# A change to a kernel

A Trainium2 kernel in Tile. Each change is traced through the code before it is run; then its result is given, and at the end why.

## The inputs

From the reference program:

~~~python
D_MODEL = 1024
BATCH = 1
SEQ = 256
DEPTH = 2
N_MIXERS = 2
N_CONV_LAYERS = (DEPTH + 1) // 2
N_MLA_LAYERS = DEPTH // 2
N_DENSE_LAYERS = (DEPTH + 1) // 2
N_MOE_LAYERS = DEPTH // 2
CONV_WIDTH = 3
N_HEADS = 8
QK_NOPE_DIM = 128
QK_ROPE_DIM = 64
QK_HEAD_DIM = QK_NOPE_DIM + QK_ROPE_DIM
V_HEAD_DIM = 128
Q_LORA_RANK = 384
KV_LORA_RANK = 256
ROPE_THETA = 10000.0
Q_BLOCK = 128
D_FF_DENSE = 2816
N_EXPERTS = 8
TOP_K = 2
D_FF_EXPERT = 2048
EPS = 1e-6
DEPTH_2 = 1
HEAD_DIM = 64
A_Q_HEADS = 8
A_KV_HEADS = 2
A_GROUP = A_Q_HEADS // A_KV_HEADS
B_HEADS = 4
B_V_DIM = 2 * HEAD_DIM
A_Q = A_Q_HEADS * HEAD_DIM
A_KV = A_KV_HEADS * HEAD_DIM
B_QK = B_HEADS * 2 * HEAD_DIM
B_V = B_HEADS * B_V_DIM
MIX_WIDTH = A_Q + B_V
IN_WIDTH = A_Q + 2 * A_KV + 2 * B_QK + B_V
D_FF = 4 * D_MODEL
GRID_W = 64
REL_BUCKETS = 32
REL_MAX_DIST = 128
_drawn_inputs = setup_inputs
def setup_inputs(seed=0):
    out = dict(first_inputs(seed))
    for name, value in second_inputs(seed + 1).items():
        if name != "x":
            out[name + "_2"] = value
    return out
def setup_inputs(seed=0):
    import zlib
    import numpy as np
    out = dict(_drawn_inputs(seed))
    spreads = {}
    factors = {'mla_q_a_norm': 8.0,
     'mla_kv_a_norm': 5.695,
     'mla_q_norm': 8.0,
     'mla_k_norm': 7.214,
     'a_q_norm_g_2': 8.0,
     'a_k_norm_g_2': 8.0,
     'b_k_norm_g_2': 10.461,
     'lambda_q1_2': 8.717,
     'lambda_k2_2': 24.414,
     'b_q_norm_g_2': 2.696,
     'b_subln_g_2': 5.709,
     'mlp_norm_g_2': 2.717}
    for name, (base, spread) in spreads.items():
        noise = np.random.default_rng([zlib.crc32(name.encode()), seed]).standard_normal(out[name].shape)
        drawn = base * np.exp(spread * noise) if base else spread * noise
        out[name] = __import__('jax').numpy.asarray(drawn.astype(out[name].dtype))
    for name, factor in factors.items():
        out[name] = (out[name] * factor).astype(out[name].dtype)
    return out
~~~

## The kernel

This version passes the check below. Parts that the changes do not touch are left out, as marked.

~~~python
import math
from contextlib import ExitStack, contextmanager
import numpy as np
import concourse.bass as bass
import concourse.tile as tile
from concourse import mybir
from concourse._compat import with_exitstack
F32 = mybir.dt.float32
F32R = mybir.dt.float32r
BF16 = mybir.dt.bfloat16
I32 = mybir.dt.int32
AF = mybir.ActivationFunctionType
OP = mybir.AluOpType
AX = mybir.AxisListType
P = 128
T = 256
D = 1024
KD = D // P
EPS = 1e-6
NEG = float(np.finfo(np.float32).min)
H, NOPE, ROPE, QK, DV = 8, 128, 64, 192, 128
QL, KL = 384, 256
FF = 2816
E, FE = 8, 2048
FF2 = 4096
LAMBDA_INIT = 0.8 - 0.6 * math.exp(-0.3 * 0)
RAW_BUFS = 8
UNIT_BUFS = 4
AHEAD = 1
MORE_BUFS = 2
IN_ORDER = (512, 0, 768, 1280, 256, 1024, 1536, 1792, 2048)
OUT_AT = (11, 12, 13)
OUT_ORDER = (0, 512, 256, 768)
@with_exitstack
def block_kernel(ctx: ExitStack, tc: tile.TileContext, i, out):
    nc = tc.nc
    const = ctx.enter_context(tc.tile_pool(name="const", bufs=1))
    small = ctx.enter_context(tc.tile_pool(name="small", bufs=2))
    raws = ctx.enter_context(tc.tile_pool(name="raws", bufs=RAW_BUFS))
    units = ctx.enter_context(tc.tile_pool(name="units", bufs=UNIT_BUFS))
    acts = ctx.enter_context(tc.tile_pool(name="acts", bufs=2))
    hts = ctx.enter_context(tc.tile_pool(name="hts", bufs=2))
    psum = ctx.enter_context(tc.tile_pool(name="psum", bufs=8, space=bass.MemoryType.PSUM))
    dram = ctx.enter_context(tc.tile_pool(name="dram", bufs=1, space=bass.MemoryType.DRAM))
    def bank(name="bank"):
        return psum.tile([P, 512], F32, tag="b", name=name)
    def mm(o, lhsT, rhs, start, stop):
        return nc.tensor.matmul(o, lhsT, rhs, start=start, stop=stop)
    def blocks(n, width=P):
        return [slice(k * width, (k + 1) * width) for k in range(n)]
    x = const.tile([P, 2, D], F32, name="x")
    for ns in blocks(2, 512):
        nc.sync.dma_start(x[:, 0, ns], i["x"][0, :P, ns])
    def row_bcast(pool, src, n, name, queue=nc.scalar, **kw):
        t = pool.tile([P, n], F32, name=name, **kw)
        queue.dma_start(t, bass.AP(tensor=src.tensor, offset=src.offset, ap=[[0, P], [1, n]]))
        return t
    gain_rows = iter([i["norm_mix"][0], i["norm_ffn"][0], i["norm_mix"][1], i["norm_ffn"][1],
                      i["attn_norm_g_2"][0], i["mlp_norm_g_2"][0]])
    def next_gain(queue=nc.scalar):
        src = next(gain_rows, None)
        return None if src is None else row_bcast(acts, src, D, "gain", queue, bufs=1)
    gain = [next_gain(nc.sync)]
    nc.sync.dma_start(x[:, 1], i["x"][0, P:, :])
    @contextmanager
    def behind(*instructions):
        with ExitStack() as stack:
            for ins in instructions:
                stack.enter_context(tc.issue_after(ins.ins))
            yield
    fence, halves = [], []
    more, turn = [], [0]
    def load(src, a, b):
        pool = raws
        if more:
            pool = more[0] if turn[0] % (RAW_BUFS + MORE_BUFS) >= RAW_BUFS else raws
            turn[0] += 1
        t = pool.tile([P, 2048], F32, tag="raw", name="raw")
        v = t[:, : a * b].rearrange("p (a b) -> p a b", a=a)
        nc.sync.dma_start(v, src.rearrange("(a p) b -> p a b", p=P))
        return v
    def split(v):
        a, b = v.shape[1], v.shape[2]
        hi = units.tile([P, 1024], F32R, tag="hi", name="w_hi")
        lo = units.tile([P, 1024], F32R, tag="lo", name="w_lo")
        hv = hi[:, : a * b].rearrange("p (a b) -> p a b", a=a)
        lv = lo[:, : a * b].rearrange("p (a b) -> p a b", a=a)
        with behind(*fence):
            halves[:] = [nc.scalar.copy(hv, v),
                         nc.vector.tensor_tensor(lv, v, hv.bitcast(F32), op=OP.subtract)]
        return hv, lv
    def rows_of(w, order=None):
        for c in order or range(0, w.shape[0], 256):
            v = load(w[c : c + 256, :], 2, D)
            for k in range(2):
                yield split(v[:, k : k + 1])
    def columns_of(w):
        for c in range(0, w.shape[1], 256):
            v = load(w[:, c : c + 256], KD, 256)
            for fs in blocks(2):
                yield split(v[:, :, fs])
    def widths(n):
        return [min(512, n - c) // P for c in range(0, n, 512)]
    def up_and_down(ups, w_down):
        upper = [columns_of(w) for w in ups]
        lower = rows_of(w_down)
        behind = 0
        for n in widths(w_down.shape[0]):
            for _ in range(0, n, 2):
                for u in upper:
                    yield next(u)
                    yield next(u)
            for _ in range(behind):
                yield next(lower)
            behind = n
        yield from lower
    def weight_parts():
        w = i["conv_w_in"][0]
        upper = [columns_of(w[:, g * D : (g + 1) * D]) for g in (1, 2, 0)]
        for _ in range(0, KD, 2):
            for u in upper:
                yield next(u)
                yield next(u)
        yield from rows_of(i["conv_w_out"][0])
        yield from up_and_down((i["ffn_w_gate"][0], i["ffn_w_up"][0]), i["ffn_w_down"][0])
        w = i["mla_w_down"][0]
        for c in range(0, D, 256):
            v = load(w[c : c + 256, :], 2, QL + KL + ROPE)
            for k in range(2):
                yield split(v[:, k : k + 1])
        for p, (qs, ks) in enumerate(zip(blocks(4, 384), blocks(4, 512))):
            vq = load(i["mla_w_uq"][0][:, qs], 3, 384)
            if p % 2 == 0:
                vkv = load(i["mla_w_ukv"][0][:, ks.start : ks.start + 1024], 2, 1024)
            yield split(vq[:, 0:2])
            yield split(vq[:, 2:3])
            yield split(vkv[:, :, blocks(2, 512)[p % 2]])
        yield from rows_of(i["mla_w_o"][0])
        more.append(raws2)
        lower = None
        for e in range(E):
            for cs in blocks(FE // 512, 512):
                for n in ("gate", "up"):
                    for rs in blocks(2, 512):
                        v = load(i[f"moe_w_{n}"][0][e][rs, cs], 4, 512)
                        for k in range(0, 4, 2):
                            yield split(v[:, k : k + 2])
                if lower is not None:
                    for _ in range(4):
                        yield next(lower)
                if cs.start == 0:
                    lower = rows_of(i["moe_w_down"][0][e])
        more.clear()
        yield from lower
        w = i["w_in_2"][0]
        for c in IN_ORDER:
            v = load(w[:, c : c + 256], KD, 256)
            for k in range(0, KD, 4):
                yield split(v[:, k : k + 4])
        yield from rows_of(i["w_out_2"][0], OUT_ORDER)
        yield from up_and_down((i["w_up_2"][0],), i["w_down_2"][0])
    stream = weight_parts()
    ready = []
    def get():
        while len(ready) <= AHEAD:
            ready.append(next(stream, None))
        return ready.pop(0)
    def hilo(hi, lo, src, scale=None):
        if scale is None:
            nc.scalar.copy(hi, src)
            nc.vector.tensor_tensor(lo, src, hi.bitcast(F32), op=OP.subtract)
        else:
            nc.scalar.activation(hi, src, AF.Copy, scale=scale)
            nc.vector.scalar_tensor_tensor(lo, src, scale, hi.bitcast(F32), op0=OP.mult, op1=OP.subtract)
    def mm3(o, a_hi, a_lo, w_hi, w_lo, start, stop):
        mm(o, a_hi, w_hi, start, False)
        mm(o, a_lo, w_hi, False, False)
        mm(o, a_hi, w_lo, False, stop)
    def proj_T(h, fresh=False):
        o = bank().rearrange("p (f t) -> p f t", f=2)
        for f in range(2):
            hi, lo = get()
            late, early = ((hi, h[1]), (lo, h[0])) if fresh and f == 0 else ((lo, h[0]), (hi, h[1]))
            for k in range(KD):
                mm(o[:, f], hi[:, k], h[0][:, k], k == 0, False)
            for k in range(KD):
                mm(o[:, f], early[0][:, k], early[1][:, k], False, False)
            for k in range(KD):
                mm(o[:, f], late[0][:, k], late[1][:, k], False, k == KD - 1)
        return o
    def new_acc():
        return [[bank("acc") for _ in range(2)] for _ in range(2)]
    def down(acc, parts, first=False, last=False):
        def one(t, n, a, k, w, start, stop):
            ts, ns = slice(t * P, (t + 1) * P), slice(n * 512, (n + 1) * 512)
            mm3(acc[t][n], a[0][:, k, ts], a[1][:, k, ts], w[0][:, 0, ns], w[1][:, 0, ns], start, stop)
        plain = parts[:-2] if last else parts
        for a, k in plain:
            w = get()
            for t in range(2):
                for n in range(2):
                    one(t, n, a, k, w, first, False)
            first = False
        if last:
            ws = [get() for _ in range(2)]
            for t in range(2):
                for n in range(2):
                    for (a, k), w in zip(parts[-2:], ws):
                        one(t, n, a, k, w, False, w is ws[1])
    ident = const.tile([P, P], F32, name="ident")
    nc.gpsimd.memset(ident, 1.0)
    nc.gpsimd.affine_select(ident, ident, pattern=[[-1, P]], base=0, channel_multiplier=1,
                            compare_op=OP.is_equal, fill=0.0)
    mhalf = const.tile([P, 32], F32, name="mhalf")
    nc.vector.memset(mhalf, -0.5)
    warm = const.tile([P, 1], F32, name="warm")
    nc.scalar.activation(warm, mhalf[:, 0:1], AF.Square)
    cols = const.tile([P, 64], F32, name="cols")
    col_of = {}
    def turn_rows(rows, r, n):
        b = bank()
        nc.tensor.transpose(b[:, :n], rows, ident[:n, :n])
        nc.vector.tensor_copy(cols[:, r : r + n], b[:, :n])
    def columns(pool):
        rows = pool.tile([10, P], F32, name="rows")
# ... lines 226 to 243 left out
    def col(name):
        r0, n = col_of[name]
        return cols[:, r0 : r0 + n]
    def power(ms, m):
        rs = small.tile([P, 32], F32, name="rs")
        nc.gpsimd.tensor_tensor(rs[:, :m], ms, mhalf[:, :m], op=OP.pow)
        return rs[:, :m]
    def norm(acc=None):
        hi = hts.tile([P, KD, T], F32R, tag="hT_hi", name="hT_hi")
        lo = hts.tile([P, KD, T], F32R, tag="hT_lo", name="hT_lo")
        xn = acts.tile([P, 2, D], F32, tag="xn", name="xn", bufs=1)
        g = gain[0]
        los = []
        def statistics(t, before=()):
            ss = small.tile([P, 2], F32, name="ss")
            for n, ns in enumerate(blocks(2, 512)):
                last = []
                if acc is not None:
                    last = [nc.vector.tensor_tensor(x[:, t, ns], x[:, t, ns], acc[t][n], op=OP.add)]
                nc.scalar.activation(xn[:, t, ns], x[:, t, ns], AF.Square, accum_out=ss[:, n : n + 1])
            ms = small.tile([P, 1], F32, name="ms")
            with behind(*before):
                nc.vector.tensor_scalar(ms, ss[:, 0:1], ss[:, 1:2], 1.0 / D, op0=OP.add, op1=OP.mult)
                mean = nc.vector.tensor_scalar(ms, ms, EPS, None, op0=OP.add)
            return power(ms, 1), last, mean
# ... lines 269 to 283 left out
        def remainders(order, last):
            with behind(*last):
                for j in order:
                    lv, v, hv, copy = los[j]
                    sub = nc.vector.tensor_tensor(lv, v, hv.bitcast(F32), op=OP.subtract)
            return [copy, sub]
# ... lines 290 to 306 left out
    def transposed(src, n, g):
        hi = hts.tile([P, n, T], F32R, tag="hT_hi", name="hT_hi")
        lo = hts.tile([P, n, T], F32R, tag="hT_lo", name="hT_lo")
        for k0 in range(0, n, 2):
            v = bank().rearrange("p (k t) -> p k t", k=2)
            m = min(2, n - k0)
            for k in range(k0, k0 + m):
                for t, ts in enumerate(blocks(2)):
                    nc.tensor.transpose(v[:, k - k0, ts], src[:, t, k * P : (k + 1) * P], ident)
            for k in range(k0, k0 + m):
                hilo(hi[:, k], lo[:, k], v[:, k - k0], g[:, k : k + 1])
        return hi, lo
    mla_tab = const.tile([P, 2, 4, 64], F32, name="mla_tab")
    axial_tab = const.tile([P, 2, 4, 64], F32, name="axial_tab")
    causal = const.tile([P, 384], F32, name="causal")
    lam = const.tile([P, 2], F32, name="lam")
    nlam = const.tile([P, 1], F32, name="nlam")
    wide_d = dram.tile([P, 4, 512], F32, name="wide_d")
    def mla_tables(pool):
        invf = row_bcast(pool, i["c_invf"], 32, "invf")
        posi = pool.tile([P, 2], I32, name="posi")
# ... lines 328 to 331 left out
        posf = pool.tile([P, 2], F32, name="posf")
        nc.vector.tensor_copy(posf, posi)
        angles = pool.tile([P, 2, 2, 32], F32, name="angles")
# ... lines 335 to 337 left out
        turns = pool.tile([P, 2, 32], F32, name="turns")
        whole = pool.tile([P, 2, 32], I32, name="whole")
# ... lines 340 to 347 left out
        over = pool.tile([P, 2, 32], F32, name="over")
# ... lines 349 to 357 left out
        sines = pool.tile([P, 2, 2, 32], F32, name="sines")
        nc.scalar.activation(sines, angles, AF.Sin)
        sin, cos = sines[:, 0], sines[:, 1]
        nsin = pool.tile([P, 2, 32], F32, name="nsin")
# ... lines 362 to 371 left out
    def axial_tables(pool):
        axcs = pool.tile([P, 2, 2, 64], F32, name="axcs")
# ... lines 374 to 385 left out
    def bias_rows(pool):
        rb = pool.tile([32, 4], F32, name="rb")
        nc.scalar.dma_start(rb, i["rel_bias_2"])
        onehot = pool.tile([32, 512], F32, name="onehot")
        nc.scalar.dma_start(onehot, i["c_bucket"])
        yield
        wide = pool.tile([4, 512], F32, name="wide")
        b = bank()
        mm(b[:4], rb, onehot, True, True)
        nc.vector.tensor_copy(wide, b[:4])
        nc.scalar.dma_start(wide_d.rearrange("p h c -> h p c"), wide[:, None, :].to_broadcast([4, P, 512]))
    def lambda_sums(pool):
        lams = [row_bcast(pool, i[f"lambda_{n}_2"][0], 64, f"lam_{n}") for n in ("q1", "k1", "q2", "k2")]
        yield
        lj = pool.tile([P, 64], F32, name="lj")
        for s in range(2):
            nc.vector.scalar_tensor_tensor(lj, lams[2 * s], 1.0, lams[2 * s + 1], op0=OP.mult, op1=OP.mult,
                                           accum_out=lam[:, s : s + 1])
    def negated_lambda():
        nc.scalar.activation(lam, lam, AF.Exp)
        nc.vector.tensor_tensor(nlam, lam[:, 1:2], lam[:, 0:1], op=OP.subtract)
        nc.vector.tensor_scalar(nlam, nlam, -LAMBDA_INIT, None, op0=OP.add)
    with tc.tile_pool(name="conv", bufs=2) as cp:
        rows = cp.tile([24, P], F32, name="rows", bufs=1)
# ... lines 410 to 413 left out
        y = [hts.tile([P, KD, T], F32R, tag=f"hT_{s}", name=f"y_{s}") for s in ("hi", "lo")]
        for f0 in range(0, KD, 2):
            pc = proj_T(h, f0 == 0)
            c_sb = cp.tile([P, 2, T], F32, name="c_sb")
            nc.scalar.copy(c_sb, pc)
            pu = proj_T(h)
            v = cp.tile([P, 2, T + 2], F32, name="v")
            nc.vector.memset(v[:, :, 0:2], 0.0)
            nc.vector.tensor_tensor(v[:, :, 2:], c_sb, pu, op=OP.mult)
            cv = cp.tile([P, 2, T], F32, name="cv")
# ... lines 424 to 430 left out
            yv = cp.tile([P, 2, T], F32, name="yv")
            nc.vector.tensor_tensor(yv, cv, pb, op=OP.mult)
            hilo(y[0][:, f0 : f0 + 2], y[1][:, f0 : f0 + 2], yv)
        acc = new_acc()
        down(acc, [(y, k) for k in range(KD)], True, True)
    def ffn(n_ff, make):
        acc, waiting = None, []
        sizes = widths(n_ff)
        for n, size in enumerate(sizes + [0]):
            made = [make() for _ in range(size // 2)]
            if n:
                acc = acc or new_acc()
                down(acc, waiting, n == 1, n == len(sizes))
            waiting = [(a, k) for a in made for k in range(2)]
        return acc
    def new_parts(pool, shape):
        return [pool.tile(shape, F32R, name=f"a_{s}") for s in ("hi", "lo")]
    h, _ = norm(acc)
    with tc.tile_pool(name="parts0", bufs=4) as parts, tc.tile_pool(name="tables", bufs=1) as tp:
        tables = [make(tp) for make in (columns, mla_tables, axial_tables, bias_rows, lambda_sums)]
        made = []
        def gated():
            pg = proj_T(h, not made)
            sg = acts.tile([P, 2, T], F32, tag="sg", name="sg")
# ... lines 455 to 459 left out
            with behind(silu, prod):
                for n, table in enumerate(tables):
                    if len(made) in (n + 1, 10):
                        next(table, None)
            made.append(a)
            return a
        acc = ffn(FF, gated)
    wider = ExitStack()
    raws2 = wider.enter_context(tc.tile_pool(name="raws2", bufs=MORE_BUFS))
    h, _ = norm(acc)
    with tc.tile_pool(name="mla", bufs=1) as mp, tc.tile_pool(name="heads", bufs=2) as hp:
        acc = new_acc()
        cut = ((0, QL), (QL, KL + ROPE))
        for k in range(0, KD, 2):
# ... lines 474 to 480 left out
        room = acts.tile([P, 2, D], F32, tag="xn", name="room", bufs=1)
        cq, ckv, junk = room[:, :, :QL], room[:, :, QL : QL + KL], room[:, :, QL + KL :]
        ss = mp.tile([P, 4], F32, name="ss4")
        ms = mp.tile([P, 4], F32, name="ms4")
        kr = mp.tile([P, 2, ROPE], F32, name="kr")
        ssr = mp.tile([P, 2], F32, name="ssr")
        for t in range(2):
            nc.scalar.activation(cq[:, t], acc[t][0][:, :QL], AF.Square, accum_out=ss[:, 2 * t : 2 * t + 1])
            squared = nc.scalar.activation(ckv[:, t], acc[t][1][:, :KL], AF.Square,
                                           accum_out=ss[:, 2 * t + 1 : 2 * t + 2])
            nc.vector.tensor_scalar(ms[:, 2 * t : 2 * t + 1], ss[:, 2 * t : 2 * t + 1], 1.0 / QL, EPS,
                                    op0=OP.mult, op1=OP.add)
            nc.vector.tensor_scalar(ms[:, 2 * t + 1 : 2 * t + 2], ss[:, 2 * t + 1 : 2 * t + 2], 1.0 / KL, EPS,
                                    op0=OP.mult, op1=OP.add)
            rs = power(ms[:, 2 * t : 2 * t + 2], 2)
            nc.vector.tensor_scalar(cq[:, t], acc[t][0][:, :QL], rs[:, 0:1], None, op0=OP.mult)
            scaled = nc.vector.tensor_scalar(ckv[:, t], acc[t][1][:, :KL], rs[:, 1:2], None, op0=OP.mult)
            nc.scalar.copy(kr[:, t], acc[t][1][:, KL : KL + ROPE])
        fence[:] = [squared, scaled]
        cqT = transposed(cq, 3, col("qa"))
        ckvT = transposed(ckv, 2, col("kva"))
        for t in range(2):
            nc.scalar.activation(junk[:, t, :ROPE], kr[:, t], AF.Square, accum_out=ssr[:, t : t + 1])
        nc.vector.tensor_scalar(ssr, ssr, 1.0 / QK, EPS, op0=OP.mult, op1=OP.add)
        def rotate(dst, src, tab, n, tmp):
            a, b = (v[:, None, :].to_broadcast([P, n, 64]) for v in tab)
            nc.vector.tensor_tensor(tmp, src, a, op=OP.mult)
            nc.vector.tensor_tensor(dst[:, :, 0:32], src[:, :, 32:64], b[:, :, 0:32], op=OP.mult)
            nc.vector.tensor_tensor(dst[:, :, 32:64], src[:, :, 0:32], b[:, :, 32:64], op=OP.mult)
            nc.gpsimd.tensor_tensor(dst, dst, tmp, op=OP.add)
        kr1 = mp.tile([P, 2, 1, ROPE], F32, name="kr1")
        krt = mp.tile([P, 1, ROPE], F32, name="krt")
        for t in range(2):
            rotate(kr1[:, t], kr[:, t, None, :], (mla_tab[:, t, 2], mla_tab[:, t, 3]), 1, krt)
        oT = [hts.tile([P, H, T], F32R, tag=f"hT_{s}", name=f"o_{s}") for s in ("hi", "lo")]
        def two_heads(p):
            wa, wb, wc = get(), get(), get()
            bq, bkv = [bank() for _ in range(2)], [bank() for _ in range(2)]
            for t, ts in enumerate(blocks(2)):
                for k in range(3):
                    w = (wa[0][:, k], wa[1][:, k]) if k < 2 else (wb[0][:, 0], wb[1][:, 0])
                    mm3(bq[t][:, :384], cqT[0][:, k, ts], cqT[1][:, k, ts], *w, k == 0, k == 2)
                for k in range(2):
                    mm3(bkv[t], ckvT[0][:, k, ts], ckvT[1][:, k, ts], wc[0][:, k], wc[1][:, k], k == 0, k == 1)
            qv = [b[:, :384].rearrange("p (h d) -> p h d", h=2) for b in bq]
            kv = [b.rearrange("p (h d) -> p h d", h=2) for b in bkv]
            ss = hp.tile([P, 8], F32, name="ss8")
            junk = hp.tile([P, QK], F32, name="junk", bufs=1)
            for t in range(2):
                for hh in range(2):
                    c = 2 * t + hh
                    nc.scalar.activation(junk, qv[t][:, hh], AF.Square, accum_out=ss[:, c : c + 1])
                    nc.scalar.activation(junk[:, :NOPE], kv[t][:, hh, :NOPE], AF.Square, accum_out=ss[:, 4 + c : 5 + c])
            yield
            nc.vector.tensor_scalar(ss[:, 0:4], ss[:, 0:4], QK * EPS, None, op0=OP.add)
            for t in range(2):
                cs = slice(4 + 2 * t, 6 + 2 * t)
                nc.vector.tensor_scalar(ss[:, cs], ss[:, cs], 1.0 / QK, ssr[:, t : t + 1], op0=OP.mult, op1=OP.add)
            r = hp.tile([P, 8], F32, name="r8")
            nc.gpsimd.tensor_tensor(r, ss, mhalf[:, :8], op=OP.pow)
            q_sb = hp.tile([P, 2, 384], F32, name="q_sb")
            k_sb = room[:, p % 2, : 2 * 384].rearrange("p (t c) -> p t c", t=2)
            tmp = room[:, p % 2, 2 * 384 :].rearrange("p (t h d) -> p t h d", t=2, h=2)
            v_sb = acts.tile([P, 512], F32, tag="sg", name="v_sb").rearrange("p (t h d) -> p t h d", t=2, h=2)
            for t in range(2):
                nope = [s[:, t, :256].rearrange("p (h d) -> p h d", h=2) for s in (q_sb, k_sb)]
                rope = [s[:, t, 256:].rearrange("p (h d) -> p h d", h=2) for s in (q_sb, k_sb)]
                nc.scalar.copy(nope[0], qv[t][:, :, :NOPE])
                rotate(rope[0], qv[t][:, :, NOPE:], (mla_tab[:, t, 0], mla_tab[:, t, 1]), 2, tmp[:, t])
                rk = r[:, 4 + 2 * t : 6 + 2 * t, None]
                nc.vector.tensor_tensor(nope[1], kv[t][:, :, :NOPE], rk.to_broadcast([P, 2, NOPE]), op=OP.mult)
                nc.gpsimd.tensor_tensor(rope[1], kr1[:, t].to_broadcast([P, 2, ROPE]), rk.to_broadcast([P, 2, ROPE]),
                                        op=OP.mult)
                nc.scalar.copy(v_sb[:, t], kv[t][:, :, NOPE:])
            yield
            qT = hp.tile([P, 3, T], F32, name="qT")
            kT = hp.tile([P, 3, T], F32, name="kT")
            for c, cs in enumerate(blocks(3)):
                v = bank().rearrange("p (s t) -> p s t", s=2)
                for t, ts in enumerate(blocks(2)):
                    nc.tensor.transpose(v[:, 0, ts], q_sb[:, t, cs], ident)
                    nc.tensor.transpose(v[:, 1, ts], k_sb[:, t, cs], ident)
                nc.vector.tensor_copy(qT[:, c], v[:, 0])
                if c < 2:
                    nc.scalar.activation(kT[:, c], v[:, 1], AF.Copy, scale=col("gk"))
                else:
                    nc.scalar.copy(kT[:, c], v[:, 1])
            yield
            parts = ((0, slice(0, P)), (1, slice(P, 384)))
            probs = []
            for hh in range(2):
                rows = slice(hh * 64, (hh + 1) * 64)
                b = bank()
                for (t, cs), ts in zip(parts, blocks(2)):
                    mm(b[:, cs], qT[:, hh, ts], kT[:, hh, : ts.stop], True, False)
                    mm(b[:, cs], qT[rows, 2, ts], kT[rows, 2, : ts.stop], False, True)
                s = hp.tile([P, 384], F32, name="s", bufs=4)
                mx = hp.tile([P, 2], F32, name="mx", bufs=4)
                sm = hp.tile([P, 2], F32, name="sm", bufs=4)
                for t, cs in parts:
                    c = 2 * t + hh
                    nc.vector.scalar_tensor_tensor(s[:, cs], b[:, cs], r[:, c : c + 1], causal[:, cs],
                                                   op0=OP.mult, op1=OP.add)
                    nc.vector.tensor_reduce(mx[:, t : t + 1], s[:, cs], axis=AX.X, op=OP.max, negate=True)
                    nc.scalar.activation(s[:, cs], s[:, cs], AF.Exp, bias=mx[:, t : t + 1], accum_out=sm[:, t : t + 1])
                probs.append((s, sm))
            yield
            pTs = []
            for s, sm in probs:
                nc.vector.reciprocal(sm, sm)
                for t, cs in parts:
                    nc.gpsimd.tensor_tensor(s[:, cs], s[:, cs], sm[:, t : t + 1].to_broadcast([P, cs.stop - cs.start]),
                                            op=OP.mult)
            yield
            for s, sm in probs:
                b = bank()
                for cs in blocks(3):
                    nc.tensor.transpose(b[:, cs], s[:, cs], ident)
                pT = hp.tile([P, 384], F32, name="pT", bufs=4)
                (nc.vector.tensor_copy if pTs else nc.scalar.copy)(pT, b[:, :384])
                pTs.append(pT)
            yield
            po = bank("po").rearrange("p (h t) -> p h t", h=2)
            for hh, pT in enumerate(pTs):
                mm(po[:, hh], v_sb[:, 0, hh], pT[:, 0:T], True, False)
                mm(po[:, hh, P:T], v_sb[:, 1, hh], pT[:, T:384], False, True)
            hilo(oT[0][:, 2 * p : 2 * p + 2], oT[1][:, 2 * p : 2 * p + 2], po)
        def advance(tasks):
            for task in list(tasks):
                if next(task, tasks) is tasks:
                    tasks.remove(task)
        acc = None
        tasks = []
        step = 0
        while step < H // 2 or tasks:
            if step < H // 2:
                tasks.append(two_heads(step))
            if step == H // 2 + 5:
                negated_lambda()
                acc = new_acc()
                down(acc, [(oT, k) for k in range(4)], True)
            advance(tasks)
            step += 1
        down(acc, [(oT, k) for k in range(4, 8)], False, True)
    with ExitStack() as moe:
        ep = moe.enter_context(tc.tile_pool(name="moe", bufs=1))
        slots = ep.tile([P, T], F32, name="slots")
        nc.gpsimd.iota(slots, pattern=[[1, T]], base=-4096, channel_multiplier=0, allow_small_or_imprecise_dtypes=True)
        pos = ep.tile([P, 2, E], F32, name="pos")
        gate = ep.tile([P, 2, E], F32, name="gate")
        most_i = ep.tile([P, 1], I32, name="most_i")
        h_hi = ep.tile([P, 2, D], F32R, name="h_hi")
        h_lo = ep.tile([P, 2, D], F32R, name="h_lo")
        with tc.tile_pool(name="route", bufs=1) as rp:
            wr = rp.tile([P, KD, E], F32, name="wr")
            nc.scalar.dma_start(wr, i["moe_router"][0].rearrange("(k p) e -> p k e", p=P))
            zero = rp.tile([P, 1, 1], F32, name="zero")
            nc.gpsimd.memset(zero, 0.0)
            wr_hi, wr_lo = (h_lo[:, s].rearrange("p (k e) -> p k e", k=KD) for s in range(2))
            for w in (wr_hi, wr_lo):
                nc.gpsimd.tensor_copy(w[:, :, E:], zero.to_broadcast([P, KD, P - E]))
            hilo(wr_hi[:, :, :E], wr_lo[:, :, :E], wr)
            ones = rp.tile([P, P], BF16, name="ones")
            nc.gpsimd.memset(ones, 1.0)
            before = rp.tile([P, P], BF16, name="before")
            nc.gpsimd.affine_select(before, ones, pattern=[[1, P]], base=0, channel_multiplier=-1,
                                    compare_op=OP.is_gt, fill=0.0)
            lower = rp.tile([P, 2, E, E], F32, name="lower")
            nc.gpsimd.memset(lower, 1.0)
            nc.gpsimd.affine_select(lower, lower, pattern=[[0, 2], [1, E], [-1, E]], base=0, channel_multiplier=0,
                                    compare_op=OP.is_gt, fill=0.0)
            h, xn = norm(acc)
            lT = bank()[:, :T]
            for k in range(KD):
                mm(lT, wr_hi[:, k], h[0][:, k], k == 0, False)
                mm(lT, wr_hi[:, k], h[1][:, k], False, False)
                mm(lT, wr_lo[:, k], h[0][:, k], False, k == KD - 1)
            lT_sb = rp.tile([E, T], F32, name="lT_sb")
            nc.vector.tensor_copy(lT_sb, lT[:E])
            pl = bank()[:, : 2 * E].rearrange("p (t e) -> p t e", t=2)
            for t, ts in enumerate(blocks(2)):
                nc.tensor.transpose(pl[:, t], lT_sb[:, ts], ident[:E, :E])
            halved = nc.scalar.copy(h_hi, xn)
            tied = rp.tile([P, 2, E, E], F32, name="tied")
            lg = rp.tile([P, 2, E], F32, name="lg")
            nc.vector.tensor_copy(lg, pl)
            me = lg[:, :, :, None].to_broadcast([P, 2, E, E])
            other = lg[:, :, None, :].to_broadcast([P, 2, E, E])
            ahead = rp.tile([P, 2, E, E], F32, name="ahead")
            nc.vector.tensor_tensor(ahead, other, me, op=OP.is_gt)
            nc.vector.tensor_tensor(tied, other, me, op=OP.is_equal)
            nc.vector.tensor_tensor(tied, tied, lower, op=OP.mult)
            nc.vector.tensor_tensor(ahead, ahead, tied, op=OP.add)
            rank = rp.tile([P, 2, E], F32, name="rank")
            nc.vector.tensor_reduce(rank, ahead, axis=AX.X, op=OP.add)
            selb = rp.tile([P, 2, E], BF16, name="selb")
            nc.vector.tensor_scalar(selb, rank, 2.0, None, op0=OP.is_lt)
            pp = bank()[:, : 3 * E].rearrange("p (t e) -> p t e", t=3)
            mm(pp[:, 0], before, selb[:, 0], True, True)
            mm(pp[:, 1], ones, selb[:, 0], True, False)
            mm(pp[:, 1], before, selb[:, 1], False, True)
            mm(pp[:, 2], ones, selb[:, 0], True, False)
            mm(pp[:, 2], ones, selb[:, 1], False, True)
            nc.vector.scalar_tensor_tensor(pos, selb, -4096.0, pp[:, 0:2], op0=OP.mult, op1=OP.add)
            most = rp.tile([P, 1], F32, name="most")
            nc.vector.tensor_reduce(most, pp[:, 2], axis=AX.X, op=OP.max)
            nc.vector.tensor_copy(most_i, most)
            def gates():
                mx = rp.tile([P, 2], F32, name="mxe")
                nc.vector.tensor_reduce(mx, lg, axis=AX.X, op=OP.max, negate=True)
                sm = rp.tile([P, 2, 2], F32, name="sme")
                for t in range(2):
                    nc.scalar.activation(gate[:, t], lg[:, t], AF.Exp, bias=mx[:, t : t + 1],
                                         accum_out=sm[:, 0, t : t + 1])
                nc.vector.reciprocal(sm[:, 0], sm[:, 0])
                for t in range(2):
                    nc.vector.scalar_tensor_tensor(gate[:, t], gate[:, t], sm[:, 0, t : t + 1], selb[:, t],
                                                   op0=OP.mult, op1=OP.mult)
                nc.vector.tensor_reduce(sm[:, 1], gate, axis=AX.X, op=OP.add)
                nc.vector.reciprocal(sm[:, 1], sm[:, 1])
                for t in range(2):
                    nc.vector.tensor_scalar(gate[:, t], gate[:, t], sm[:, 1, t : t + 1], None, op0=OP.mult)
            chosen = [None]
            def choice(e0):
                pick = ep.tile([P, 2, 2, P], F32R, name="pick", bufs=2)
                for t in range(2):
                    chosen[0] = nc.vector.tensor_tensor(pick[:, t], slots[:, None, :P].to_broadcast([P, 2, P]),
                                                        pos[:, t, e0 : e0 + 2, None].to_broadcast([P, 2, P]),
                                                        op=OP.is_equal)
                return pick
            pick = choice(0)
            fence[:] = [halved, *chosen]
            with behind(*chosen):
                nc.vector.tensor_tensor(h_lo, xn, h_hi.bitcast(F32), op=OP.subtract)
                gates()
        parts = moe.enter_context(tc.tile_pool(name="parts1", bufs=2))
        def gather(pick):
            hi = hts.tile([P, KD, T], F32R, tag="hT_hi", name="x_hi")
            lo = hts.tile([P, KD, T], F32R, tag="hT_lo", name="x_lo")
            for src, dst, copy in ((h_hi, hi, nc.scalar.copy), (h_lo, lo, nc.vector.tensor_copy)):
                for k0 in range(0, KD, 2):
                    v = bank().rearrange("p (k s) -> p k s", k=2)
                    for k in range(2):
                        ks = slice((k0 + k) * P, (k0 + k + 1) * P)
                        for t in range(2):
                            mm(v[:, k], src[:, t, ks], pick[:, t].rearrange("p e s -> p (e s)"), t == 0, t == 1)
                    copy(dst[:, k0 : k0 + 2], v)
            return hi, lo
        def placing(pick, e):
            put = ep.tile([P, T], F32R, name="put", bufs=2)
            gslot = ep.tile([P, 1], F32, name="gslot", bufs=2)
            b = bank()
            for t, ts in enumerate(blocks(2)):
                nc.tensor.transpose(b[:, ts], pick[:, t, e % 2].bitcast(F32), ident)
            for t in range(2):
                mm(b[:, T : T + 1], pick[:, t, e % 2].bitcast(F32), gate[:, t, e : e + 1], t == 0, t == 1)
            nc.scalar.copy(put, b[:, :T])
            nc.vector.tensor_copy(gslot, b[:, T : T + 1])
            return put, gslot
        def wide(xe):
            b = bank()
            for k0 in range(0, KD, 2):
                w = get()
                for k in range(2):
                    mm3(b, xe[0][:, k0 + k], xe[1][:, k0 + k], w[0][:, k], w[1][:, k], k0 + k == 0, k0 + k == KD - 1)
            return b
        def gated_y(place, yb):
            y = acts.tile([P, 2, D], F32R, tag="xn", name="y", bufs=1)
            for n, ns in enumerate(blocks(2, 512)):
                hilo(y[:, 0, ns], y[:, 1, ns], yb[n], place[1])
            return place[0], y
        def scatter(put, y, rows_first=False):
            places = [(t, n) for t in range(2) for n in range(2)]
            last = []
            for t, n in sorted(places, key=lambda v: v if rows_first else v[::-1]):
                ts, ns = blocks(2)[t], blocks(2, 512)[n]
                b = bank()
                with behind(*last):
                    mm(b, put[:, ts], y[:, 0, ns], True, False)
                    product = mm(b, put[:, ts], y[:, 1, ns], False, True)
                    add = nc.vector.tensor_tensor(x[:, t, ns], x[:, t, ns], b, op=OP.add)
                if rows_first:
                    last = [product, add]
        NC = FE // 512
        def the_rest():
            wg_all, wu_all, wd_all = (i[f"moe_w_{n}"][0] for n in ("gate", "up", "down"))
            n_most = nc.values_load(most_i[0:1, 0:1], min_val=0, max_val=T)
            with tc.If(n_most > P):
                pick2 = ep.tile([P, 2, P], F32, tag="pick", name="pick2", bufs=2)
                put2 = ep.tile([P, T], F32, tag="put", name="put2", bufs=2)
                g2 = ep.tile([P, 1], F32, tag="gslot", name="g2", bufs=2)
                def streamed(src):
                    w = parts.tile([P, 512], F32, tag="a_lo", name="w")
                    nc.sync.dma_start(w, src)
                    return w
                for e in range(E):
# ... lines 777 to 779 left out
                    room = hts.tile([P, 2, D], F32, tag="hT_lo", name="room")
# ... lines 781 to 790 left out
                    for k0 in range(0, KD, 4):
                        v = bank().rearrange("p (k s) -> p k s", k=4)
                        for k in range(4):
                            ks = slice((k0 + k) * P, (k0 + k + 1) * P)
                            for t in range(2):
                                mm(v[:, k], h_hi[:, t, ks].bitcast(F32), pick2[:, t], t == 0, False)
                                mm(v[:, k], h_lo[:, t, ks].bitcast(F32), pick2[:, t], False, t == 1)
                        nc.vector.tensor_copy(x2[:, k0 : k0 + 4], v)
                    yb = [bank("yb") for _ in range(2)]
                    for c, cs in enumerate(blocks(NC, 512)):
# ... lines 801 to 806 left out
                        sg = acts.tile([P, 512], F32, tag="sg", name="sg")
# ... lines 808 to 812 left out
                        a2 = parts.tile([P, 4, P], F32, tag="a_hi", name="a2")
# ... lines 814 to 820 left out
                    for t, ts in enumerate(blocks(2)):
                        for ns in blocks(2, 512):
                            b = bank()
                            mm(b, put2[:, ts], y2[:, ns], True, True)
                            nc.vector.tensor_tensor(x[:, t, ns], x[:, t, ns], b, op=OP.add)
        pair = gather(pick)
        a = yb = place = done = None
        for g in range(E * NC + 1):
            e, c = divmod(g, NC)
            if g < E * NC:
# ... lines 831 to 834 left out
                sg = acts.tile([P, 512], F32, tag="sg", name="sg")
# ... lines 836 to 863 left out
        the_rest()
        scatter(*done, True)
    wider.close()
    h, _ = norm()
    with tc.tile_pool(name="two", bufs=1) as bp, tc.tile_pool(name="heads2", bufs=2) as hp:
        bias = acts.tile([P, 2, 4, T], F32, tag="xn", name="bias", bufs=1)
# ... lines 870 to 873 left out
        aqT = bp.tile([P, 4, T], F32, name="aqT")
        akT = bp.tile([P, 2, T], F32, name="akT")
        bqT = bp.tile([P, 4, T], F32, name="bqT")
        bkT = bp.tile([P, 4, T], F32, name="bkT")
        va = bp.tile([P, 2, P], F32, name="va")
        vb = bp.tile([P, 2, 512], F32, name="vb")
        raq = bp.tile([P, 2, 2, 4], F32, name="raq")
        rbq = bp.tile([P, 2, 2, 4], F32, name="rbq")
        mT = [hts.tile([P, KD, T], F32R, tag=f"hT_{s}", name=f"m_{s}") for s in ("hi", "lo")]
        def columns_in():
            o = bank().rearrange("p (t c) -> p t c", t=2)
            ws = (get(), get())
            for t, ts in enumerate(blocks(2)):
                for k in range(KD):
                    w = ws[k // 4]
                    mm3(o[:, t], h[0][:, k, ts], h[1][:, k, ts], w[0][:, k % 4], w[1][:, k % 4], k == 0, k == KD - 1)
            return o
        def square_sums(v, n):
            sq = hp.tile([P, 2, n, 64], F32, name="sq", bufs=1)
            nc.scalar.activation(sq, v, AF.Square)
            ss = hp.tile([P, 2, n], F32, name="ss64")
            nc.vector.tensor_reduce(ss, sq, axis=AX.X, op=OP.add)
            return ss
        def power_of(dst, ss, a, b):
            nc.vector.tensor_scalar(ss, ss, a, b, op0=OP.mult, op1=OP.add)
            n = ss.shape[2]
            nc.gpsimd.tensor_tensor(dst, ss, mhalf[:, : 2 * n].rearrange("p (t h) -> p t h", t=2), op=OP.pow)
        def rotate2(dst, src, tab, n):
            tmp = hp.tile([P, 2, n, 64], F32, name="tmp2", bufs=1)
            for t in range(2):
                nc.vector.tensor_tensor(tmp[:, t], src[:, t], axial_tab[:, t, tab, None, :].to_broadcast([P, n, 64]),
                                        op=OP.mult)
                sv = axial_tab[:, t, tab + 1].rearrange("p (a s d) -> p a s d", a=2, s=2)
                dv, xv = (z[:, t].rearrange("p h (a s d) -> p h a s d", a=2, s=2) for z in (dst, src))
                for s in range(2):
                    nc.vector.tensor_tensor(dv[:, :, :, s], xv[:, :, :, 1 - s],
                                            sv[:, None, :, s].to_broadcast([P, n, 2, 16]), op=OP.mult)
            nc.gpsimd.tensor_tensor(dst, dst, tmp, op=OP.add)
        def turn(dst, y, copy):
            v = bank().rearrange("p (j t) -> p j t", j=2)
            for t, ts in enumerate(blocks(2)):
                for j in range(2):
                    nc.tensor.transpose(v[:, j, ts], y[:, t, j], ident)
            copy(dst, v)
        def keys_a():
# ... lines 919 to 923 left out
            rs = hp.tile([P, 2, 2], F32, name="rs2")
            power_of(rs, ss, 1.0 / 64, EPS)
            y = hp.tile([P, 2, 2, 64], F32, name="yk", bufs=1)
            rotate2(y, v, 2, 2)
            yd = hp.tile([P, 2, 2, 2, 64], F32, name="yd", bufs=1)
# ... lines 929 to 932 left out
        def queries_a(u):
            o = columns_in()
            v = o.rearrange("p t (h d) -> p t h d", h=4)
            ss = square_sums(v, 4)
            yield
            power_of(raq[:, u], ss, 1.0, 64 * EPS)
            y = hp.tile([P, 2, 4, 64], F32, name="yq")
            rotate2(y, v, 0, 4)
            yield
            turn(aqT[:, 2 * u : 2 * u + 2], y.rearrange("p t (j c) d -> p t j (c d)", j=2), nc.vector.tensor_copy)
        def queries_b(u):
            o = columns_in()
            v = o.rearrange("p t (h d) -> p t h d", h=4)
            ss = square_sums(v, 4)
            y = hp.tile([P, 2, 256], F32, name="yq")
            nc.scalar.copy(y, o)
            yield
            power_of(rbq[:, u], ss, 1.0, 64 * EPS)
            yield
            turn(bqT[:, 2 * u : 2 * u + 2], y.rearrange("p t (j c) -> p t j c", j=2), nc.vector.tensor_copy)
        def keys_b(u):
            o = columns_in()
            v = o.rearrange("p t (h d) -> p t h d", h=4)
            ss = square_sums(v, 4)
            yield
            rs = hp.tile([P, 2, 4], F32, name="rs4")
            power_of(rs, ss, 1.0 / 64, EPS)
            y = hp.tile([P, 2, 4, 64], F32, name="yq")
            nc.vector.tensor_tensor(y, v, rs[:, :, :, None].to_broadcast([P, 2, 4, 64]), op=OP.mult)
            yield
            turn(bkT[:, 2 * u : 2 * u + 2], y.rearrange("p t (j c) d -> p t j (c d)", j=2),
                 lambda d, s: nc.scalar.activation(d, s, AF.Copy, scale=col("bk")))
        def values_b(u):
            o = columns_in()
            nc.scalar.copy(vb[:, :, u * 256 : (u + 1) * 256], o)
            yield
        def scores(qT, kT, j, jk):
            res = [bank().rearrange("p (t k) -> p t k", t=2) for _ in range(2)]
            for t, ts in enumerate(blocks(2)):
                for c, rows in enumerate(blocks(2, 64)):
                    mm(res[c][:, t], qT[rows, j, ts], kT[rows, jk], True, True)
            return res
        def turned(s, copy):
            v = bank().rearrange("p (k q) -> p k q", k=2)
            for t, ts in enumerate(blocks(2)):
                for k, ks in enumerate(blocks(2)):
                    nc.tensor.transpose(v[:, k, ts], s[:, t, ks], ident)
            pT = hp.tile([P, 2, T], F32, name="pT", bufs=3)
            copy(pT, v)
            return pT
        def heads_a(j):
            probs = []
            for c, b in enumerate(scores(aqT, akT, j, j // 2)):
                s = hp.tile([P, 2, T], F32, name="s", bufs=5)
                rq = raq[:, j // 2, :, 2 * (j % 2) + c]
                mx = hp.tile([P, 2], F32, name="mx", bufs=4)
                nc.vector.tensor_reduce(mx, b, axis=AX.X, op=OP.max, negate=True)
                nc.vector.tensor_tensor(mx, mx, rq, op=OP.mult)
                sm = hp.tile([P, 2], F32, name="sm", bufs=4)
# ... lines 992 to 1008 left out
        def heads_b(hh):
            probs = []
            for c, b in enumerate(scores(bqT, bkT, hh, hh)):
                s = hp.tile([P, 2, T], F32, name="s", bufs=5)
                rq = rbq[:, hh // 2, :, 2 * (hh % 2) + c]
                mx = hp.tile([P, 2], F32, name="mx", bufs=4)
                sm = hp.tile([P, 2], F32, name="sm", bufs=4)
                for t in range(2):
                    nc.vector.scalar_tensor_tensor(s[:, t], b[:, t], rq[:, t : t + 1], bias[:, t, hh],
                                                   op0=OP.mult, op1=OP.add)
                nc.vector.tensor_reduce(mx, s, axis=AX.X, op=OP.max, negate=True)
                for t in range(2):
                    nc.scalar.activation(s[:, t], s[:, t], AF.Exp, bias=mx[:, t : t + 1], accum_out=sm[:, t : t + 1])
# ... lines 1022 to 1038 left out
            ss = hp.tile([P, 2], F32, name="ssb")
            mb = hp.tile([P, 2, P], F32, name="mb")
# ... lines 1041 to 1043 left out
            rs = hp.tile([P, 2], F32, name="rsb")
# ... lines 1045 to 1050 left out
            hilo(mT[0][:, 4 + hh], mT[1][:, 4 + hh], v, col("sub"))
        at = {0: [keys_a()], 1: [queries_a(0)], 2: [queries_b(0)], 3: [keys_b(0), heads_a(0)],
              4: [queries_a(1), heads_a(1)], 5: [queries_b(1), heads_b(0)], 6: [keys_b(1), heads_b(1)],
              7: [values_b(0), heads_a(2)], 8: [values_b(1), heads_a(3), heads_b(2)], 9: [heads_b(3)]}
        tasks = []
        step = 0
        acc = None
        while step <= max(at) or tasks:
            for n, ks in enumerate(((0, 1), (4, 5), (2, 3))):
                if step == OUT_AT[n]:
                    acc = acc or new_acc()
                    down(acc, [(mT, k) for k in ks], n == 0)
            tasks += at.get(step, [])
            advance(tasks)
            step += 1
        down(acc, [(mT, k) for k in (6, 7)], False, True)
    h, _ = norm(acc)
    with tc.tile_pool(name="parts2", bufs=4) as parts:
        def squared():
            pu = proj_T(h)
            r = acts.tile([P, 2, T], F32, tag="sg", name="sg")
            nc.scalar.activation(r, pu, AF.Relu)
            nc.vector.tensor_tensor(r, r, r, op=OP.mult)
            a = new_parts(parts, [P, 2, T])
            hilo(a[0], a[1], r)
            return a
        acc = ffn(FF2, squared)
# ... lines 1078 to 1099 left out
_INS = [
# ... lines 1101 to 1106 left out
def kernel(**inputs):
    import concourse.bacc as _bacc
    from concourse.bass_utils import run_bass_kernel_spmd as _run
    nc = _bacc.Bacc("TRN2", target_bir_lowering=False, num_devices=1)
    arrays, aps = {}, {}
    given = {name: np.ascontiguousarray(inputs[name]) for name in _INS} | _constants()
    for name, a in given.items():
        arrays[f"in_{name}_dram"] = a
        aps[name] = nc.dram_tensor(f"in_{name}_dram", a.shape, mybir.dt.from_np(a.dtype), kind="ExternalInput").ap()
    out = nc.dram_tensor("out_0_dram", (1, T, D), F32, kind="ExternalOutput").ap()
# ... lines 1117 to 1121 left out
~~~

## The check

Each version is built for the chip and then run in the instruction-level simulator with its race detector on. The run must end, and the outputs must be finite and agree with the reference within bounds. A version can fail by a data race, a semaphore race, a deadlock, NaN or inf, wrong values, a read of memory that it has not written, or a refusal by the build. The simulator fills memory that was never written with NaN and refuses most reads of bytes that still belong to an earlier tile. Tile gives a tile its slot at its first write; tiles of one tag take their slots in the order in which the code first writes them, while other ready work may be reordered; a deadlock over slots is found when the kernel is built. The race detector takes semaphore waits and drains, with what follows from them, as order. Queue order serves between TensorE's matmuls and transposes, except in the row-tile case below; on another engine it does not order a compute instruction's write after an earlier compute instruction's read, whatever the distance. It also counts as data races, when nothing orders them, two engines on one PSUM bank and 32-partition quadrant, reads included; two matmuls from different row tiles of one tiling mode into one bank and quadrant; and two Pool instructions in which different Q7 cores both read or both write the same 16 partitions, the cores being counted from each operand's start partition. A wait on an engine's compute instruction covers its earlier compute instructions. Most reads of SBUF or PSUM bytes last written under another tensor's name are refused, padding included.

## Change 1, to the kernel above

~~~diff
--- before.py
+++ after.py
@@ -29,7 +29,8 @@
 AHEAD = 1
 MORE_BUFS = 2
 IN_ORDER = (512, 0, 768, 1280, 256, 1024, 1536, 1792, 2048)
-OUT_AT = (11, 12, 13)
+MLA_OUT_AT = (7, 9, 10)
+OUT_AT = (10, 12, 13)
 OUT_ORDER = (0, 512, 256, 768)
 @with_exitstack
 def block_kernel(ctx: ExitStack, tc: tile.TileContext, i, out):
@@ -615,13 +616,15 @@
         while step < H // 2 or tasks:
             if step < H // 2:
                 tasks.append(two_heads(step))
-            if step == H // 2 + 5:
-                negated_lambda()
-                acc = new_acc()
-                down(acc, [(oT, k) for k in range(4)], True)
+            for n, at in enumerate(MLA_OUT_AT):
+                if step == at:
+                    if n == 0:
+                        negated_lambda()
+                        acc = new_acc()
+                    down(acc, [(oT, k) for k in (2 * n, 2 * n + 1)], n == 0)
             advance(tasks)
             step += 1
-        down(acc, [(oT, k) for k in range(4, 8)], False, True)
+        down(acc, [(oT, k) for k in range(2 * len(MLA_OUT_AT), 8)], False, True)
     with ExitStack() as moe:
         ep = moe.enter_context(tc.tile_pool(name="moe", bufs=1))
         slots = ep.tile([P, T], F32, name="slots")
~~~

### Trace

**Step 1. The hunks.**
- Hunk 1: adds `MLA_OUT_AT = (7, 9, 10)` and moves `OUT_AT[0]` from 11 to 10. This touches when `new_acc()` takes four slots of PSUM tag `"b"` (8 slots, one bank each) and when `mT[:, 0:2]` is read.
- Hunk 2a: the single `down` at step 9 over `oT` parts 0..3 becomes three calls: step 7 (parts 0, 1, with `negated_lambda()` and `new_acc()`), step 9 (parts 2, 3) and step 10 (parts 4, 5). This touches `oT`, `acc`, `lam`, `nlam`, and tags `hi`/`lo` (4 slots each).
- Hunk 2b: the final `down` covers `range(6, 8)` in place of `range(4, 8)`.

**Step 2. Timing of `two_heads`.** The generator has six `yield`s and so seven segments. Task p is appended at step p and runs segment j at step p+j.
- seg0: `bq`, `bkv` (4 banks), held until seg1's copies.
- seg2: three banks `v`, each read inside the segment.
- seg3: two banks `b`.
- seg4: no bank.
- seg5: two banks.
- seg6: `po`, then `hilo(oT[..][:, 2p:2p+2], ...)`.

`oT` parts are written in the `advance` of step 6 (parts 0, 1), 7 (2, 3), 8 (4, 5) and 9 (6, 7). Task 3 ends in step 9: `next` returns the default and the task is removed.

**Step 3. Does every `step == at` fire?** The condition is `while step < H // 2 or tasks`.
- Step 7: tasks 1, 2, 3 are live, so n=0 fires. Parts 0, 1 were written at step 6.
- Step 8: no match. `advance` finishes task 2.
- Step 9: task 3 is live, so n=1 fires for parts 2, 3, written at step 7. `advance` runs seg6 of task 3 and removes it. `step` becomes 10.
- Step 10: `10 < 4` is false and `tasks` is empty, so the loop exits before the `for`.

The call for `at = 10` never runs. The passing code agrees with this count: its `H // 2 + 5` = 9 is the last trip. The closing line uses `range(2 * len(MLA_OUT_AT), 8)` = (6, 7). Parts 4 and 5 of `oT` therefore never enter `acc`, and only 2+2+2 = 6 `get()` calls are made for the 8 parts of `rows_of(i["mla_w_o"][0])`.

**Step 4. The final `down`.** `last=True`, `plain = parts[:-2]` is empty, and `ws = [get() for _ in range(2)]` returns rows 4 and 5 of `mla_w_o`, which multiply heads 6 and 7. Shapes agree (`[P,1,1024]`), so these lines build. The values are wrong here already, and two parts of `mla_w_o` (k = 6, 7) stay in the stream.

**Step 5. Who consumes the two leftover parts?** The stream is one generator, and `get()` pops in order. The routing block calls no `get()`. The next printed consumer is `wide(xe)`. Its call site lies in lines 831 to 863, which are left out, so the argument rests on the printed body and on stream order: the passing stream follows `mla_w_o` with gate parts `split(v[:, k : k + 2])` of shape `[P, 2, 512]`, which only `wide` indexes that way.

In `wide`:
`w = get()`, then `for k in range(2): mm3(b, xe[0][:, k0 + k], xe[1][:, k0 + k], w[0][:, k], w[1][:, k], ...)`.

The first `w` is now `split(v[:, k : k + 1])` from `rows_of`, with `a = 1` and `b = 1024`, so `hv` has shape `[P, 1, 1024]`.
- k = 0: `w[0][:, 0]` is `[P, 1024]` as the moving operand, and the output `b = bank()` is `[P, 512]`. The Trainium skill, page "PSUM — Partial Sum Buffer", states that one matmul writes at most 512 fp32 columns, one bank. A moving operand of 1024 columns against a 512-column output is not a legal matmul.
- k = 1: `w[0][:, 1]` indexes position 1 of an axis of size 1.

Both happen while the kernel is traced, before any simulation. The illegal matmul at k = 0 comes first.

**Step 6. Does the offset break elsewhere too?** If `wide` were passed, every later consumer would stay two parts behind. Down rows (`[P,1,1024]`) would reach `wide`, and gate/up parts (`[P,2,512]`) would reach consumers that slice `w[0][:, 0, ns]` with `ns` = 512:1024, beyond a width of 512. `columns_in` indexes `w[0][:, k % 4]` and expects `[P,4,256]`, but its first two parts would be down rows with `a = 1`. The mismatch repeats in printed lines, so the refusal does not depend on the unseen call site.

**Step 7. PSUM slots from step 7.** `acc` holds 4 of 8 banks from step 7 until the next `norm(acc)`. The remaining work at step 7 is task 1 seg6 (1 bank), task 2 seg5 (2 banks) and task 3 seg4 (none). Step 8 has `po` plus two banks, and step 9 has `po`. Each of these banks is read by a copy or `hilo` in its own segment, which needs no later slot. The banks from step 6 (task 3's scores, task 1's transposes, task 0's `po`) are also read in their own segments. Four free slots suffice, so no slot cycle forms.

**Step 8. Accumulation flags.** `first` is `n == 0`, so `start=True` reaches only part 0, once per bank `acc[t][n]`. `down` then sets `first = False`. Each `acc` tile owns a bank, so the `start=True` matmuls of `po` and the transposes clear no bits there.

**Step 9. Unit slots.** At step 7 all twelve attention parts were popped by step 3, and `ready` holds `w_o` row 0. Each `get()` splits one part ahead, and `down` consumes each part directly. At most three units are live in the last call (two `ws` and one ahead), within `UNIT_BUFS = 4`.

**Step 10. `negated_lambda()` two steps earlier.** It reads `lam`, written by `accum_out=lam[:, s : s + 1]` in `lambda_sums` during the first FFN, which is traced earlier. It still runs once, under `n == 0`. Its ScalarE neighbours are softmax `Exp` and copies.

**Step 11. `OUT_AT[0] = 10`.** This reads `mT` parts 0, 1, written by `heads_a(0)` (started at step 3) and `heads_a(1)` (step 4). The writing lines, 992 to 1008, are left out, as are most of the `yield`s of `heads_b`, so neither the write step nor the bank count at step 10 can be formed. The last `columns_in` runs at step 8, so the `get()` order is unaffected by this move. All of this is traced after the expert block.

**Step 12. Weighing.** Step 3 shows on every schedule that the third `down` is skipped. This drops two heads, which would give wrong values, and it shifts the weight stream by two parts. The shift hands a `[P,1,1024]` part to `wide`, giving an oversize matmul operand and an index past the axis at trace time. That is met before scheduling, so before any slot deadlock from step 11 and before wrong values in the simulator. The forecast is a refusal by the build.

Verdict before the run: the build refuses it (chance of passing: 2 in 100).

### Result

The version was refused by the build.

~~~text
AssertionError: matmul output free dimension mismatch: expected 1024 (rhs free dimension), but got 512
  line 837, in block_kernel: bg = wide(xe)
  line 748, in wide: mm3(b, xe[0][:, k0 + k], xe[1][:, k0 + k], w[0][:, k], w[1][:, k], k0 + k == 0, k0 + k == KD - 1)
  line 177, in mm3: mm(o, a_hi, w_hi, start, False)
  line 49, in mm: return nc.tensor.matmul(o, lhsT, rhs, start=start, stop=stop)
~~~

## Trying a fix

Steps 3 to 5 found it: the 1024 is an `mla_w_o` row left by the unreached `at = 10`; the 512 is the bank in `wide`. The loop must reach step 10; widening its condition keeps `MLA_OUT_AT` whole. `OUT_AT` needs nothing: its unchanged 13 already fired.

~~~diff
--- before.py
+++ after.py
@@ -614,5 +614,5 @@
         tasks = []
         step = 0
-        while step < H // 2 or tasks:
+        while step <= max(MLA_OUT_AT) or tasks:
             if step < H // 2:
                 tasks.append(two_heads(step))
~~~

Trip 10 now runs with no task left and adds parts 4 and 5, both written at step 8; the closing call adds 6 and 7. Eight parts are popped for eight rows, so `wide` gets its own shapes again. The bound 10 exceeds 3, so all four tasks start. The open risk is the earlier `OUT_AT[0]`, which takes four banks beside partly left-out head code, and any race that the new schedule exposes. A pass is likelier. Chance of passing: 83 in 100.

The patched version passed the check.

The patched version passed, which confirms that trip 10 runs and the weight stream stays aligned; it was not run on a chip. The patch cures the fault and adds no wait. Trip 10 has no head task left, so in the code its call stands directly before the closing one, with no head work between them. Ending the entries at a trip that already ran was another place to mend. `OUT_AT[0] = 10` passed only together with the rest.

## Why change 1 failed

The rule comes from the code: `get()` pops one ordered stream, so a part that its own consumer leaves behind goes to the next one, whatever its shape. Before the change the two `down` calls over `oT` took 4 + 4 = 8 parts, one per 128 rows of `mla_w_o`, and the first stood at step 9, the loop's last trip. That kept the unchanged `wide` on its own parts.

On a chip. The build refuses this version, so no program exists and nothing reaches a chip.

The trace in hindsight. Steps 3 and 5 decided it, and their conclusions hold. One clause of Step 5 is false: `wide` is not the only code that indexes a `[P, 2, 512]` part that way, since `two_heads` does so with `wc[0][:, k]`. Its parts were all popped by step 3 of the loop, so it takes none after `mla_w_o`. Step 5 rested on a left-out call site, which the message confirms as `bg = wide(xe)`; the assertion is a shape match with rhs rather than the 512-column limit cited there. The dropped heads of Step 3 and the wrong weight rows of Step 4 never ran, since the build stopped first; the patched version has neither fault. Step 11 left `OUT_AT[0] = 10` open on left-out lines; the patched version keeps it, together with the step-7 `new_acc()` of Steps 7 to 10, and passes the check.

To carry over. When work is moved to fixed step numbers inside a loop that ends once its tasks run out, run the loop to its last trip and confirm that each step number is reached. Then count the `get()` calls against the parts that the weight stream yields for that matrix.
